# A change to a kernel

A Trainium2 kernel in Tile. Each change is traced through the code before it is run; then its result is given, and at the end why.

## The inputs

From the reference program:

~~~python
D_MODEL = 1024
BATCH = 1
SEQ = 512
DEPTH = 1
EPS = 1e-6
D_FF = 2816
MLA_HEADS = 8
MLA_Q_RANK = 384
MLA_KV_RANK = 256
MLA_NOPE = 64
MLA_ROPE = 32
MLA_V = 64
MLA_THETA = 10000.0
MLA_WIDTH = MLA_HEADS * MLA_V
DIL_HEADS = 8
DIL_HEAD_DIM = 64
DIL_PATTERNS = ((128, 1), (512, 4), (2048, 16))
DIL_WIDTH = DIL_HEADS * DIL_HEAD_DIM
ROPE_THETA = 500000.0
ROPE_DIM = DIL_HEAD_DIM // 4
N_BRANCH = 2
Q_BLOCK = 128
NEG = -1e30
IN_SPLITS = (MLA_Q_RANK, MLA_KV_RANK, MLA_ROPE, DIL_WIDTH, DIL_WIDTH, DIL_WIDTH, N_BRANCH * D_MODEL)
IN_DIM = int(sum(IN_SPLITS))
DEPTH_2 = 2
CHUNK = 64
N_MIXERS = 2
N_LAYERS_A = (DEPTH_2 + N_MIXERS - 1) // N_MIXERS
N_LAYERS_B = DEPTH_2 // N_MIXERS
CONV_A_WIDTH = 31
CONV_B_WIDTH = 3
N_GROUPS = 4
EXPERTS_PER_GROUP = 8
N_EXPERTS = N_GROUPS * EXPERTS_PER_GROUP
TOP_K = 2
D_EXPERT = D_MODEL // 2
ROUTE_BLOCK = 128
ALPHA = (2.0 * DEPTH_2) ** 0.25
BETA = (8.0 * DEPTH_2) ** -0.25
LN_EPS = 1e-5
_drawn_inputs = setup_inputs
def setup_inputs(seed=0):
    out = dict(first_inputs(seed))
    for name, value in second_inputs(seed + 1).items():
        if name != "x":
            out[name + "_2"] = value
    return out
def setup_inputs(seed=0):
    import zlib
    import numpy as np
    out = dict(_drawn_inputs(seed))
    spreads = {}
    factors = {'a_b_in_2': 8.0,
     'a_b_dw_2': 8.0,
     'a_ln_g_2': 8.0,
     'a_ln_b_2': 8.0,
     'a_b_out_2': 4.026,
     'ffn_ln_g_2': 2.944,
     'ffn_ln_b_2': 3.198,
     'r_b_group_2': 4.534,
     'r_b_expert_2': 5.727}
    for name, (base, spread) in spreads.items():
        noise = np.random.default_rng([zlib.crc32(name.encode()), seed]).standard_normal(out[name].shape)
        drawn = base * np.exp(spread * noise) if base else spread * noise
        out[name] = __import__('jax').numpy.asarray(drawn.astype(out[name].dtype))
    for name, factor in factors.items():
        out[name] = (out[name] * factor).astype(out[name].dtype)
    return out
~~~

## The kernel

This version passes the check below. Parts that the changes do not touch are left out, as marked.

~~~python
import math
from contextlib import ExitStack
import numpy as np
import concourse.bass as bass
import concourse.tile as tile
from concourse import mybir
from concourse.bass import ds
from concourse._compat import with_exitstack
F32 = mybir.dt.float32
F32R = mybir.dt.float32r
BF = mybir.dt.bfloat16
I32 = mybir.dt.int32
# ... lines 13 to 16 left out
P = 128
T = 512
D = 1024
DC = 8
DFF = 2816
EPS = 1e-6
# ... lines 23 to 25 left out
NSLAB = 22
# ... lines 27 to 42 left out
def layout(inp):
    r = {}
    def tiles(w, order=None, width=256):
# ... lines 46 to 75 left out
    for l in range(2):
        r[f"ada{l}"] = tiles(inp["ada_w_2"][l])
    r["a_in"], r["a_out"] = tiles(inp["a_w_in_2"][0]), tiles(inp["a_w_out_2"][0])
    r["b_in"], r["b_out"] = tiles(inp["b_w_in_2"][0]), tiles(inp["b_w_out_2"][0])
# ... lines 80 to 87 stand in the diff
    c = {}
    ident = np.eye(P, dtype=f)
    tri = np.triu(np.ones((P, P), f), 1)
    rot = np.zeros((P, P), f)
# ... lines 92 to 99 left out
    tabs = []
# ... lines 101 to 116 left out
    for r in range(P):
# ... lines 118 to 123 left out
        else:
            v[r] = (0, 0, 0, 1)
            w[r] = (0, 0, 0, 0)
    tabs += [t, u, v, w]
    eye = np.tile(np.eye(32, dtype=f), (4, 1))
    c["cst"] = np.concatenate([ident, tri, rot] + tabs + [eye], axis=1).astype(f)
    q = np.arange(T)[:, None]
    k = np.arange(T)[None, :]
    dd = np.abs(q - k)
    cnt = (dd <= 64).astype(int) + ((dd % 4 == 0) & (dd <= 256)) + ((dd % 16 == 0) & (dd <= 1024))
    mask = np.where(cnt > 0, np.log(np.maximum(cnt, 1).astype(np.float64)), NEG).astype(f)
    c["msk"] = mask
    j = np.arange(T)
    rows = np.zeros((3, T), f)
    rows[0] = j
    rows[2, :128] = (j[:128] // 64) * T + j[:128] % 64
    rows[1, :32] = np.arange(32)
    rows[1, 32:64] = np.arange(32) * T
    rows[1, 64:68] = np.arange(4)
    rows[1, 128:256] = np.arange(128)
    c["rws"] = rows
    return c
CST_W = 3 * P + 24 + 32
class Drv:
    def __init__(self, nslab):
        self.jobs = []
        self.n = nslab
    def job(self, fn, alloc=(), free=(), blocks=(), pieces=(), splits=None):
        self.jobs.append(dict(fn=fn, alloc=list(alloc), free=list(free), blocks=list(blocks), pieces=list(pieces)))
        return len(self.jobs) - 1
# ... lines 154 to 157 left out
        for j, job in enumerate(self.jobs):
# ... lines 159 to 164 left out
        for nme, b in born.items():
            for t in range(b, J):
                use[t] += 1
        for job in self.jobs:
# ... lines 169 to 171 left out
        for j, job in enumerate(self.jobs):
# ... lines 173 to 204 left out
def body(ctx, tc, A, out, stop=99, dbg=None):
    nc = tc.nc
    vec, act, pe, pool, sp = nc.vector, nc.scalar, nc.tensor, nc.gpsimd, nc.sync
    drv = Drv(NSLAB)
    S = {}
    cp = ctx.enter_context(tc.tile_pool(name="cp", bufs=1))
    slab = ctx.enter_context(tc.tile_pool(name="slab", bufs=NSLAB))
    wk = ctx.enter_context(tc.tile_pool(name="wk", bufs=8))
    sm = ctx.enter_context(tc.tile_pool(name="sm", bufs=16))
    mmp = ctx.enter_context(tc.tile_pool(name="mmp", bufs=6, space=PSUM))
    axp = ctx.enter_context(tc.tile_pool(name="axp", bufs=2, space=PSUM))
    uid = [0]
    def nm(s):
        uid[0] += 1
        return f"{s}_{uid[0]}"
    def w_(dt=F32, shape=(P, T)):
        return wk.tile(list(shape), dt, name=nm("w"), tag="w")
    def s_(n=16, dt=F32):
        return sm.tile([P, n], dt, name=nm("s"), tag="s")
    def mm_():
        return mmp.tile([P, T], F32, name=nm("mm"), tag="mm")
    def ax_():
        return axp.tile([P, T], F32, name=nm("ax"), tag="ax")
# ... lines 228 to 230 left out
        S[name] = slab.tile(list(shape), dt, name=nm(name), tag="slab")
# ... lines 232 to 239 left out
        t = slab.tile([P, 2, b["kc"], P], F32R, name=nm("hl"), tag="slab")
# ... lines 241 to 247 left out
    def piece(name, src, kc, ncols=256):
        return dict(name=name, src=src, n=kc * ncols, pat="p (k n) -> p k n", dim=dict(k=kc))
    def blk(p, kc, c0, fn=None):
# ... lines 251 to 253 left out
        for job in drv.jobs:
# ... lines 255 to 263 left out
    def gemm(blocks, xh, xl, psums):
        kc = blocks[0]["kc"]
        for k in range(kc):
            for b, ps in zip(blocks, psums):
                h, l = xh(k), xl(k)
                pe.matmul(ps, b["hi"][:, k, :], h, start=(k == 0), stop=False)
                pe.matmul(ps, b["hi"][:, k, :], l, start=False, stop=False)
                pe.matmul(ps, b["lo"][:, k, :], h, start=False, stop=(k == kc - 1))
    cst = cp.tile([P, CST_W], F32, name="cst")
    ident = cst[:, 0:P]
    tri = cst[:, P : 2 * P]
    rotm = cst[:, 2 * P : 3 * P]
    def tabc(i, j):
        o = 3 * P + 4 * i + j
        return cst[:, o : o + 1]
    onesf = cp.tile([P, P], F32, name="onesf")
    mhalf = cp.tile([P, 4], F32, name="mhalf")
    cols = cp.tile([P, NCOL], F32, name="cols")
    eye32 = cst[:, 3 * P + 24 : 3 * P + 56]
    mods = cp.tile([P, 2, 48], F32, name="mods")
    mods1 = cp.tile([P, 2, 48], F32, name="mods1")
    gb = cp.tile([P, 8], F32, name="gb")
    cact = cp.tile([P, 8], F32, name="cact")
    hpost = cp.tile([P, 16], F32, name="hpost")
    lncol = cp.tile([P, 3, 4, 8], F32, name="lncol")
# ... lines 289 to 294 left out
    def mod_cols():
        flush()
        vec.tensor_tensor(gb, mods1[:, 0, 16:24], cols[:, VOFF["a_b_out_2"] : VOFF["a_b_out_2"] + 8], ALU.mult)
        for i, (g, b, l, lm, base) in enumerate(LNS):
            gc = cols[:, VOFF[g] + 8 * l : VOFF[g] + 8 * l + 8]
            bc = cols[:, VOFF[b] + 8 * l : VOFF[b] + 8 * l + 8]
            sc, sh = mods1[:, lm, base + 8 : base + 16], mods[:, lm, base : base + 8]
            vec.tensor_tensor(lncol[:, i, 0, :], gc, sc, ALU.mult)
            vec.tensor_tensor(lncol[:, i, 1, :], bc, sc, ALU.mult)
# ... lines 304 to 311 stand in the diff
            pe.matmul(ps[:, t : t + 1], ssum[:, t * P : (t + 1) * P], onesf[:, 0:1], start=True, stop=True)
        return ps[:, 0:4]
    def bcast(c4):
        pb = ax_()
        for t in range(4):
            pe.transpose(pb[:, t * P : (t + 1) * P], c4[:, t : t + 1].to_broadcast([P, P]), ident)
        r = w_()
        act.activation(r, pb, AF.Copy)
        return r
    def rstd_cols(ssum, n, eps):
        ps = token_cols(ssum)
# ... lines 323 to 329 left out
    class Sum:
        def __init__(self, eng=None):
            self.t = None
            self.eng = eng or vec
        def add(self, x):
            if self.t is None:
                self.t = x
            else:
                n = w_()
                self.eng.tensor_tensor(n, self.t, x, op=ALU.add)
                self.t = n
# ... lines 341 to 344 left out
    def H(c):
        return S[f"h{c // 4}"][:, c % 4, :]
# ... lines 347 to 350 left out
    SH4 = (P, 4, T)
    XAL = [(f"{a}{i}", SH4, F32R) for a in ("xh", "xl") for i in (0, 1)]
    XFR = [a[0] for a in XAL]
    def prep_rms(c, g, sq):
        x = H(c)
        act.activation(XH(c), x, AF.Copy, scale=g)
        vec.scalar_tensor_tensor(XL(c), x, g, f32(XH(c)), op0=ALU.mult, op1=ALU.subtract)
# ... lines 358 to 364 left out
    st = {}
    def start():
        act.dma_start(cols, A["cols"])
        xv = A["xT"].rearrange("(c p) t -> p c t", p=P)
# ... lines 369 to 376 left out
    drv.job(start, alloc=[("h0", SH4, F32), ("h1", SH4, F32)])
    late_ = []
    def flush():
        todo = late_[:]
        late_.clear()
        for f in todo:
            f()
# ... lines 384 to 402 left out
        act.dma_start(t, bass.AP(tensor=pos.tensor, offset=pos.offset, ap=[[0, P], [1, T]]))
# ... lines 404 to 418 left out
        vec.tensor_scalar(kk, kk, M, M, op0=ALU.add, op1=ALU.subtract)
        for cc in (C1, C2, C3):
            vec.scalar_tensor_tensor(a, kk, -cc, a, op0=ALU.mult, op1=ALU.add)
        vec.tensor_scalar(a, a, tabc(i, 1), PI_LO, op0=ALU.add, op1=ALU.min)
# ... lines 423 to 532 left out
        drv.job(fn, alloc=list(alloc), free=[f"{tag}f0", f"{tag}f1"] + list(frees))
# ... lines 534 to 542 left out
    def dump(name):
        if dbg and name in dbg:
            def fn():
                for c in range(DC):
                    sp.dma_start(dbg[name][c * P : (c + 1) * P, :], H(c))
            drv.job(fn)
# ... lines 549 to 560 left out
    drv.job(first_prep, alloc=XAL)
# ... lines 562 to 572 left out
    def tblk(arr, j, kc=DC, width=256):
# ... lines 574 to 576 left out
    def gjob(bl, xh, xl, evac, alloc=(), free=()):
# ... lines 578 to 583 left out
        drv.job(fn, alloc=alloc, free=free, blocks=bl)
    def proj(js, evac, alloc=(), free=()):
        gjob([tblk("w_in", j) for j in js], XH, XL, evac, alloc, free)
    def to_tok(src, dst, j):
        pt = ax_()
# ... lines 589 to 593 left out
        vec.tensor_tensor(t, ps, st["R"], ALU.mult)
# ... lines 595 to 621 left out
            vec.tensor_tensor(t, S["tab"][:, 1 + i, :], st["R"], ALU.mult)
# ... lines 623 to 632 left out
            vec.scalar_tensor_tensor(q0, ps, sc, st["R"], op0=ALU.mult, op1=ALU.mult)
# ... lines 634 to 645 left out
            vec.tensor_tensor(t, ps, st["R"], ALU.mult)
# ... lines 647 to 675 left out
             lambda i, ps, h0=h0: vec.tensor_tensor(Qt(h0 + i), ps, S["tab"][:, i % 2, :], ALU.mult),
# ... lines 677 to 704 left out
        for kc in range(4):
# ... lines 706 to 713 left out
        vn, on = ("vd", "ob") if i < 8 else ("va", "oa")
        j = (i % 8) // 2
        po = mm_()
        for kc in range(4):
# ... lines 718 to 725 left out
    drv.job(ld_mask, alloc=[("mask", SH4, F32)])
# ... lines 727 to 753 left out
        drv.job(fn, alloc=al, free=fr)
    dump2("oah", "oah")
    dump2("obh", "obh")
    YAL = [(f"{a}{i}", SH4, F32R) for a in ("yh", "yl") for i in (0, 1)]
    YFR = [a[0] for a in YAL]
# ... lines 759 to 766 left out
        def ev_g(i, ps, c=c):
            t = w_()
            vec.tensor_tensor(t, ps, st["R"], ALU.mult)
# ... lines 770 to 783 left out
        drv.job(fn1, blocks=bl, free=["oah", "oal", "obh", "obl"] if c == 7 else [])
    def simple_out(arr, xh, xl, evac, frees, alloc):
        for a, b in ((0, 4), (4, 6), (6, 8)):
            gjob([tblk(arr, j) for j in range(a, b)], xh, xl, lambda i, ps, a=a: evac(a + i, ps),
                 alloc=alloc if a == 0 else [], free=frees if b == 8 else [])
# ... lines 789 to 794 left out
    simple_out("w_out", YH, YL, ev_mix, YFR, [("mf0", SH4, F32), ("mf1", SH4, F32)])
    post_rms("m", lambda c: col("mix_post_g", c), rms_next("ffn2_pre_g"), alloc=XAL)
    dump("h2")
# ... lines 798 to 803 stand in the diff
        drv.job(side, pieces=pc, alloc=al)
    drv.job(mod_cols)
# ... lines 806 to 809 left out
    dump("h3")
    if stop <= 3:
# ... lines 812 to 832 stand in the diff
            vec.tensor_tensor(m, v[:, 0:4], v[:, 0:4], ALU.mult)
            vec.tensor_tensor(m, v[:, 4:8], m, ALU.subtract)
# ... lines 835 to 843 stand in the diff
            (pool if c % 2 else vec).tensor_tensor(z, z, self.N, op=ALU.add)
            return z
    def CV(c):
        return S[f"cv{c // 4}"][:, c % 4, :]
    def conv_a():
# ... lines 849 to 856 left out
        drv.job(zero, alloc=[(n, (P, w), F32) for n, w in (("ua0", 1564), ("ub0", 1620), ("ua1", 1564), ("ub1", 1620))])
# ... lines 858 to 861 left out
        def conv(c):
# ... lines 863 to 875 left out
                    vec.tensor_tensor(o, o, st["ln"].sh, ALU.subtract)
# ... lines 877 to 879 left out
                vec.scalar_tensor_tensor(o, ps, b, st["ln"].sh, op0=ALU.add, op1=ALU.subtract)
                st["ln"].add(o)
        for c in range(DC + 1):
            bl = [tblk("a_in", c), tblk("a_in", 8 + c)] if c < DC else []
            def fn(c=c, bl=bl):
                if c < DC:
# ... lines 886 to 893 stand in the diff
                    act.activation(sg, ps[1], AF.Sigmoid, bias=col("a_b_in_2", 8 + c))
                    vec.scalar_tensor_tensor(u, ps[0], col("a_b_in_2", c), sg, op0=ALU.add, op1=ALU.mult)
                    taps(c)
                    for g in range(4):
                        for k in range(4):
# ... lines 899 to 901 left out
                            if (4 * g + k) % 8 < 5:
# ... lines 903 to 934 stand in the diff
            def fn(c=c, bl=bl):
                ps = [mm_() for _ in bl]
# ... lines 937 to 944 left out
                for j in (1, 2):
                    vec.scalar_tensor_tensor(o, up[:, j : j + T], col("b_w_dw_2", 8 * j + c), o, op0=ALU.mult, op1=ALU.add)
                vec.tensor_tensor(o, ps[0], o, ALU.mult)
                to_y(c, o)
# ... lines 949 to 999 stand in the diff
        W1 = wkA[:, 0:128].rearrange("p (t n) -> p t n", t=4)
# ... lines 1001 to 1003 left out
        gm, gs, gi = s_(4), s_(4), s_(4)
        vec.tensor_reduce(gm, G, axis=AX.X, op=ALU.max)
# ... lines 1006 to 1011 left out
        vec.tensor_reduce(gs, W4b, axis=AX.X, op=ALU.add)
        vec.tensor_scalar(w4, w4, 0.0, BIGI, op0=ALU.is_lt, op1=ALU.mult)
# ... lines 1014 to 1016 left out
        vec.tensor_reduce(gi, W4, axis=AX.X, op=ALU.min)
        vec.tensor_tensor(W4, i4, b3(gi, 4), ALU.not_equal)
        vec.tensor_scalar(w4, w4, NEG, None, op0=ALU.mult)
        W4x = w4.rearrange("p (t n o) -> p t n o", t=4, o=1).to_broadcast([P, 4, 4, 8])
        vec.tensor_tensor(W1.rearrange("p t (g e) -> p t g e", g=4), E.rearrange("p t (g e) -> p t g e", g=4), W4x, ALU.add)
        m1, m2, e1 = s_(4), s_(4), s_(4)
# ... lines 1023 to 1038 left out
        vec.tensor_scalar(q, e, 1.0, None, op0=ALU.add)
# ... lines 1040 to 1070 left out
        vec.tensor_scalar(fi, fl, 64.0, None, op0=ALU.is_gt)
        rb["flag"] = fi
        for i in range(4):
            pb = ax_()
# ... lines 1075 to 1091 stand in the diff
        ix = s_(1, I32)
        j1 = w_()
        for i in range(2):
            vec.scalar_tensor_tensor(j1, rw[:, i, :], sc, tokr, op0=ALU.is_equal, op1=ALU.mult, accum_out=wc[:, i : i + 1])
        vec.tensor_tensor(ix, wc[:, 0:1], wc[:, 1:2], ALU.add)
        return ix
    def slot_weight(sc):
        rw = S["rowsl"]
        wc = s_(4)
        j1 = w_()
        for i in range(2):
            vec.scalar_tensor_tensor(j1, rw[:, i, :], sc, rw[:, 2 + i, :], op0=ALU.is_equal, op1=ALU.mult,
                                     accum_out=wc[:, i : i + 1])
        vec.tensor_tensor(wc[:, 2:3], wc[:, 0:1], wc[:, 1:2], ALU.add)
        return wc[:, 2:3]
    def slot_onehot(sc, pt):
        rw = S["rowsl"]
        vec.tensor_scalar(pt, rw[:, 0, :], sc, None, op0=ALU.is_equal)
        vec.scalar_tensor_tensor(pt, rw[:, 1, :], sc, f32(pt), op0=ALU.is_equal, op1=ALU.add)
# ... lines 1111 to 1126 stand in the diff
            for ps, w in ((pg, wts[0:2]), (pu, wts[2:4])):
                for s in range(2):
                    o = k * P + 64 * s
                    pe.matmul(ps[64 * s : 64 * s + 64, :], xe[:, 1, o : o + 64], w[s][:, k4, :],
                              start=(k == 0), stop=(k == DC - 1))
    def hidden_a(pg, pu):
# ... lines 1133 to 1140 stand in the diff
        for k in range(4):
            pe.transpose(pt[:, k * P : (k + 1) * P], hd[:, k * P : (k + 1) * P], ident)
        act.activation(ht, pt, AF.Copy)
    def down(half, ht, wts, pd):
        for k2 in range(2):
            k = 2 * half + k2
            for n in range(2):
                for s in range(2):
                    pe.matmul(pd[n][64 * s : 64 * s + 64, :], ht[:, k * P + 64 * s : k * P + 64 * s + 64],
                              wts[s][:, k2, n * T : (n + 1) * T], start=(k == 0), stop=(k == 3))
    def weigh(pd, wc, ye):
        for n in range(2):
            a = slice(n * T, (n + 1) * T)
            act.activation(ye[:, 0, a], pd[n], AF.Copy, scale=wc)
            vec.scalar_tensor_tensor(ye[:, 1, a], pd[n], wc, f32(ye[:, 0, a]), op0=ALU.mult, op1=ALU.subtract)
    def combine(l, ptile, ye, each=None):
        for c in range(DC):
            py = mm_()
            for i in range(2):
                pe.matmul(py, ye[:, i, c * P : (c + 1) * P], ptile, start=(i == 0), stop=(i == 1))
            vec.scalar_tensor_tensor(H(c), py, mod(l, 40 + c, True), H(c), op0=ALU.mult, op1=ALU.add)
            if each:
# ... lines 1163 to 1169 stand in the diff
        hidden_b(hidden_a(pg, pu), ht)
    def whole_b(l, sc, ye, wd, ht):
        wc = slot_weight(sc)
        pt = w_(F32R)
        slot_onehot(sc, pt)
        pd = [mm_(), mm_()]
        for h in range(2):
            down(h, ht, wd[h], pd)
        weigh(pd, wc, ye)
        combine(l, pt, ye)
    def moe(l, last):
        eg, eu, ed = A["e_w_gate_2"][l], A["e_w_up_2"][l], A["e_w_down_2"][l]
# ... lines 1182 to 1285 stand in the diff
            for i in range(MAXB):
                vec.tensor_scalar(tmp, cum, float(i), None, op0=ALU.is_le)
# ... lines 1288 to 1290 left out
            vec.tensor_scalar(eid, eid, 31.0, None, op0=ALU.min)
            it = rows[:, 128 : 128 + MAXB]
# ... lines 1293 to 1334 stand in the diff
                    o = w_()
                    act.activation(o, z, AF.Identity, bias=col("ffn_ln_b_2", 8 + c), scale=col("ffn_ln_g_2", 8 + c))
                    sp.dma_start(out[c * P : (c + 1) * P, :], o)
                else:
                    t = w_()
                    vec.tensor_scalar(t, z, lnc(1, 0, c), lnc(1, 1, c), op0=ALU.mult, op1=ALU.add)
                    act.activation(XH(c), t, AF.Copy)
# ... lines 1342 to 1357 stand in the diff
    "x", "positions", "ffn1_pre_g", "ffn1_post_g", "ffn1_w_gate", "ffn1_w_up", "ffn1_w_down", "mix_pre_g", "w_in",
    "b_gate", "q_norm_g", "w_uq", "kv_norm_g", "w_uk", "w_uv", "w_branch_a", "w_branch_b", "w_out", "mix_post_g",
# ... lines 1360 to 1365 left out
def kernel(**inputs):
# ... lines 1367 to 1371 left out
    vals.update(constants())
    for n, a in vals.items():
# ... lines 1374 to 1380 stand in the diff
~~~

## The check

Each version is built for the chip and then run in the instruction-level simulator with its race detector on. The run must end, and the outputs must be finite and agree with the reference within bounds. A version can fail by a data race, a semaphore race, a deadlock, NaN or inf, wrong values, a read of memory that it has not written, or a refusal by the build. The simulator fills memory that was never written with NaN and refuses most reads of bytes that still belong to an earlier tile. Tile gives a tile its slot at its first write; tiles of one tag take their slots in the order in which the code first writes them, while other ready work may be reordered; a deadlock over slots is found when the kernel is built.

## Change 1, to the kernel above

~~~diff
--- before.py
+++ after.py
@@ -80,8 +80,10 @@
     rw = np.concatenate([inp["r_w_group_2"], inp["r_w_expert_2"]], axis=2)
     r["rw"] = np.ascontiguousarray(rw.reshape(2, 8, P, 36).transpose(2, 0, 1, 3))
     r["rbias"] = np.ascontiguousarray(np.concatenate([inp["r_b_group_2"], inp["r_b_expert_2"]], axis=1))
-    for n in ("e_w_gate_2", "e_w_up_2", "e_w_down_2"):
-        r[n] = np.ascontiguousarray(inp[n])
+    for n, k in (("e_w_gate_2", 4), ("e_w_up_2", 4), ("e_w_down_2", 2)):
+        w = inp[n]
+        w = w.reshape(2, 32, 2, k, P, w.shape[3])
+        r[n] = np.ascontiguousarray(w.transpose(0, 1, 2, 4, 3, 5))
     return r
 def constants():
     f = np.float32
@@ -304,8 +306,45 @@
             vec.tensor_tensor(lncol[:, i, 1, :], lncol[:, i, 1, :], sh, ALU.add)
             vec.tensor_scalar(lncol[:, i, 2, :], gc, ALPHA, None, op0=ALU.mult)
             vec.tensor_scalar(lncol[:, i, 3, :], bc, ALPHA, None, op0=ALU.mult)
+        for l in range(2):
+            gs, bs = lncol[:, 2 * l, 0, :], lncol[:, 2 * l, 1, :]
+            t = w_()[:, 0:288].rearrange("p (k n) -> p k n", k=DC)
+            ps = ax_()
+            for c in range(DC):
+                vec.tensor_scalar(t[:, c, :], rwt[:, l, c, :], bs[:, c : c + 1], None, op0=ALU.mult)
+                vec.tensor_scalar(rwt[:, l, c, :], rwt[:, l, c, :], gs[:, c : c + 1], None, op0=ALU.mult)
+            for c in range(DC):
+                pe.matmul(ps[:, 0:36], onesf, t[:, c, :], start=(c == 0), stop=(c == DC - 1))
+            for c in range(DC):
+                pe.matmul(ps[:, 64:100], onesf, rwt[:, l, c, :], start=(c == 0), stop=(c == DC - 1))
+            vec.tensor_tensor(rbt[:, l, :], ps[:, 0:36], rbt[:, l, :], ALU.add)
+            vec.tensor_copy(rut[:, l, :], ps[:, 64:100])
     def lnc(i, k, c):
         return lncol[:, i, k, c : c + 1]
+    rwt = cp.tile([P, 2, DC, 36], F32, name="rwt")
+    rbt = cp.tile([P, 2, 36], F32, name="rbt")
+    rut = cp.tile([P, 2, 36], F32, name="rut")
+    rows = cp.tile([P, 256], F32, name="rows")
+    tokr = cp.tile([P, T], F32, name="tokr")
+    rows2 = cp.tile([P, P], F32, name="rows2")
+    pcol = cp.tile([P, 32], F32, name="pcol")
+    trib = cp.tile([P, P], BF, name="trib")
+    onesb = cp.tile([P, P], BF, name="onesb")
+    def moe_consts():
+        act.dma_start(rwt, A["rw"])
+        rbs = A["rbias"]
+        act.dma_start(rbt, bass.AP(tensor=rbs.tensor, offset=rbs.offset, ap=[[0, P], [36, 2], [1, 36]]))
+        rw = A["rws"]
+        act.dma_start(rows, bass.AP(tensor=rw.tensor, offset=rw.offset + T, ap=[[0, P], [1, 256]]))
+        act.dma_start(tokr, bass.AP(tensor=rw.tensor, offset=rw.offset, ap=[[0, P], [1, T]]))
+        act.dma_start(rows2, bass.AP(tensor=rw.tensor, offset=rw.offset + 2 * T, ap=[[0, P], [1, P]]))
+        vec.tensor_copy(trib, tri)
+        vec.memset(onesb, 1.0)
+        pt = ax_()
+        pe.transpose(pt[:, 0:P], rows2, ident)
+        vec.tensor_copy(pcol[:, 0:1], pt[:, 0:1])
+        pe.transpose(pt[:, P : 2 * P], rows[:, 128:256], ident)
+        vec.tensor_copy(pcol[:, 1:2], pt[:, P : P + 1])
     def token_cols(ssum):
         ps = ax_()
         for t in range(4):
@@ -798,6 +837,7 @@
     if stop <= 2:
         run()
         return
+    drv.job(moe_consts)
     ffn("r", A["ffn2_g"], A["ffn2_u"], A["ffn2_d"])
     while sides:
         pc, side, al = take_side()
@@ -812,21 +852,32 @@
         run()
         return
     class Stat:
-        def __init__(self):
-            self.s, self.q = Sum(pool), Sum()
+        def __init__(self, on_pe=False):
+            self.on_pe = on_pe
+            self.s, self.q = Sum(pool), Sum(pool if on_pe else vec)
+            self.ps = ax_() if on_pe else None
+            self.n = 0
         def shift(self, y0):
             pb = ax_()
             pe.matmul(pb, onesf, y0, start=True, stop=True)
             self.sh = w_()
             act.activation(self.sh, pb, AF.Copy, scale=1.0 / P)
         def add(self, y):
-            self.s.add(y)
+            if self.on_pe:
+                for t in range(4):
+                    pe.matmul(self.ps[:, t : t + 1], y[:, t * P : (t + 1) * P], onesf[:, 0:1],
+                              start=(self.n == 0 and t == 0), stop=(self.n == DC - 1), skip_group_check=True)
+            else:
+                self.s.add(y)
             self.q.add(square(y))
+            self.n += 1
         def end(self):
-            ps = ax_()
+            ps = self.ps or ax_()
             for i, x in enumerate((self.s.t, self.q.t)):
-                for t in range(4):
-                    pe.matmul(ps[:, 4 * i + t : 4 * i + t + 1], x[:, t * P : (t + 1) * P], onesf[:, 0:1], start=True, stop=True)
+                if x is not None:
+                    for t in range(4):
+                        pe.matmul(ps[:, 4 * i + t : 4 * i + t + 1], x[:, t * P : (t + 1) * P], onesf[:, 0:1],
+                                  start=(not self.on_pe and i == 0 and t == 0), stop=True, skip_group_check=True)
             v = s_(8)
             vec.tensor_scalar(v, ps[:, 0:8], 1.0 / D, None, op0=ALU.mult)
             m = s_(4)
@@ -835,9 +886,11 @@
             vec.tensor_scalar(m, m, 0.0, LN_EPS, op0=ALU.max, op1=ALU.add)
             r = s_(8)
             pool.tensor_tensor(r[:, 0:4], m, mhalf, op=ALU.pow)
-            self.R = bcast(r[:, 0:4])
             vec.scalar_tensor_tensor(r[:, 4:8], v[:, 0:4], -1.0, r[:, 0:4], op0=ALU.mult, op1=ALU.mult)
-            self.N = bcast(r[:, 4:8])
+            self.r = r
+        def rows(self):
+            self.R = bcast(self.r[:, 0:4])
+            self.N = bcast(self.r[:, 4:8])
         def apply(self, c, y):
             z = w_()
             vec.tensor_tensor(z, y, self.R, ALU.mult)
@@ -886,8 +939,6 @@
                     ps = [mm_() for _ in bl]
                     gemm(bl, XH, XL, ps)
                 flush()
-                if c:
-                    conv(c - 1)
                 if c < DC:
                     s = c % 2
                     sg, u = w_(), w_()
@@ -903,32 +954,73 @@
                                 vec.tensor_copy(d, x)
                             else:
                                 act.activation(d, x, AF.Copy)
+                if c:
+                    conv(c - 1)
+                if c < DC:
                     vec.tensor_scalar(H(c), H(c), ALPHA, gb[:, c : c + 1], op0=ALU.mult, op1=ALU.add)
             drv.job(fn, blocks=bl, alloc=[("cv0", SH4, F32), ("cv1", SH4, F32)] if c == 0 else [],
                     free=XFR if c == 7 else (["ua0", "ub0", "ua1", "ub1"] if c == 8 else []))
         def ln():
             L = st["ln"]
             L.end()
+            L.rows()
             for c in range(DC):
                 z = L.apply(c, CV(c))
                 act.activation(z, z, AF.Silu, bias=col("a_ln_b_2", c), scale=col("a_ln_g_2", c))
                 to_y(c, z)
         drv.job(ln, alloc=YAL, free=["cv0", "cv1"])
+    NAT = [(f"nat{i}", (P, 2, D), F32) for i in range(2)]
     def ev_res(l):
+        def nat(t):
+            return S[f"nat{t // 2}"][:, t % 2, :]
+        def turn_rows(hf):
+            for t in range(4):
+                pt = mm_()
+                for c in range(4):
+                    pe.transpose(pt[:, c * P : (c + 1) * P], H(4 * hf + c)[:, t * P : (t + 1) * P], ident)
+                if hf:
+                    st[f"nt{t}"] = pt
+                else:
+                    act.activation(nat(t)[:, 0:T], pt, AF.Copy)
+        def router(c):
+            for t in range(4):
+                pe.matmul(st["pl"][:, t * 36 : (t + 1) * 36], H(c)[:, t * P : (t + 1) * P], rwt[:, l, c, :],
+                          start=(c == 0 and t == 0), stop=(c == DC - 1), skip_group_check=True)
         def ev(c, ps):
             vec.scalar_tensor_tensor(H(c), ps, mod(l, 16 + c, True), H(c), op0=ALU.mult, op1=ALU.add)
             if c == 0:
-                st["ln"] = Stat()
+                L = st["ln"] = Stat()
                 def first():
-                    st["ln"].shift(H(0))
+                    L.shift(H(0))
                     for k in range(DC):
-                        vec.tensor_tensor(H(k), H(k), st["ln"].sh, ALU.subtract)
+                        vec.tensor_tensor(H(k), H(k), L.sh, ALU.subtract)
                     for k in range(4):
-                        st["ln"].add(H(k))
+                        L.add(H(k))
+                    def second():
+                        st["pl"] = ax_()
+                        for k in range(4):
+                            router(k)
+                        turn_rows(0)
+                    late_.append(second)
                 late_.append(first)
             elif c >= 4:
                 st["ln"].add(H(c))
+                if c == 5:
+                    late_.append(lambda: [router(4), router(5)])
+                if c == 7:
+                    flush()
+                    router(6)
+                    router(7)
+                    turn_rows(1)
         return ev
+    def rows_out(l):
+        r = st["ln"].r
+        for t in range(4):
+            sc, b = r[:, t : t + 1], r[:, 4 + t : 5 + t]
+            nt = S[f"nat{t // 2}"][:, t % 2, :]
+            act.activation(nt[:, 0:T], nt[:, 0:T], AF.Identity, bias=b, scale=sc)
+            act.activation(nt[:, T:D], st[f"nt{t}"], AF.Identity, bias=b, scale=sc)
+            act.dma_start(hrow[l][t * P : (t + 1) * P, :], nt)
     def conv_b():
         for c in range(DC):
             bl = [tblk("b_in", 8 * i + c) for i in range(3)]
@@ -949,51 +1041,24 @@
             al = YAL + [("up_", SH4, F32), ("up2_", SH4, F32)] if c == 0 else []
             drv.job(fn, blocks=bl, alloc=al, free=(XFR + ["up_", "up2_"]) if c == 7 else [])
     HNAT = (P, 2, D)
-    def HF(c):
-        return S[f"hf{c // 4}"][:, c % 4, :]
-    rwt = cp.tile([P, 2, DC, 36], F32, name="rwt")
-    rbt = cp.tile([P, 2, 36], F32, name="rbt")
-    rows = cp.tile([P, 256], F32, name="rows")
-    tokr = cp.tile([P, T], F32, name="tokr")
-    rows2 = cp.tile([P, P], F32, name="rows2")
-    pcol = cp.tile([P, 32], F32, name="pcol")
-    trib = cp.tile([P, P], BF, name="trib")
-    onesb = cp.tile([P, P], BF, name="onesb")
-    def moe_consts():
-        act.dma_start(rwt, A["rw"])
-        rbs = A["rbias"]
-        act.dma_start(rbt, bass.AP(tensor=rbs.tensor, offset=rbs.offset, ap=[[0, P], [36, 2], [1, 36]]))
-        rw = A["rws"]
-        act.dma_start(rows, bass.AP(tensor=rw.tensor, offset=rw.offset + T, ap=[[0, P], [1, 256]]))
-        act.dma_start(tokr, bass.AP(tensor=rw.tensor, offset=rw.offset, ap=[[0, P], [1, T]]))
-        act.dma_start(rows2, bass.AP(tensor=rw.tensor, offset=rw.offset + 2 * T, ap=[[0, P], [1, P]]))
-        vec.tensor_copy(trib, tri)
-        vec.memset(onesb, 1.0)
-        pt = ax_()
-        pe.transpose(pt[:, 0:P], rows2, ident)
-        vec.tensor_copy(pcol[:, 0:1], pt[:, 0:1])
-        pe.transpose(pt[:, P : 2 * P], rows[:, 128:256], ident)
-        vec.tensor_copy(pcol[:, 1:2], pt[:, P : P + 1])
     iota32 = rows[:, 0:32]
     iotaE = rows[:, 32:64]
     iota4 = rows[:, 64:68]
     rb = {}
     dp = ctx.enter_context(tc.tile_pool(name="dp", bufs=1, space=bass.MemoryType.DRAM))
     hrow = [dp.tile([T, D], F32, name=f"hrow{l}") for l in range(2)]
-    def logits(l):
-        pl = ax_()
-        for k in range(DC):
-            for t in range(4):
-                pe.matmul(pl[:, t * 36 : (t + 1) * 36], HF(k)[:, t * P : (t + 1) * P], rwt[:, l, k, :],
-                          start=(k == 0 and t == 0), stop=(k == DC - 1), skip_group_check=True)
-        return pl
     def route(l, pl):
         def b3(ap, n):
             return ap.rearrange("p (t o) -> p t o", o=1).to_broadcast([P, 4, n])
         lg = w_()
         L = lg[:, 0:144].rearrange("p (t n) -> p t n", t=4)
-        vec.tensor_tensor(L, pl[:, 0:144].rearrange("p (t n) -> p t n", t=4),
-                          rbt[:, l : l + 1, :].to_broadcast([P, 4, 36]), ALU.add)
+        r = st["ln"].r
+        lg2 = w_()
+        L2 = lg2[:, 0:144].rearrange("p (t n) -> p t n", t=4)
+        vec.tensor_tensor(L, pl[:, 0:144].rearrange("p (t n) -> p t n", t=4), b3(r[:, 0:4], 36), ALU.mult)
+        vec.tensor_tensor(L2, rut[:, l : l + 1, :].to_broadcast([P, 4, 36]), b3(r[:, 4:8], 36), ALU.mult)
+        vec.tensor_tensor(L2, L2, rbt[:, l : l + 1, :].to_broadcast([P, 4, 36]), ALU.add)
+        vec.tensor_tensor(L, L, L2, ALU.add)
         G = L[:, :, 0:4]
         E = L[:, :, 4:36]
         wkA = w_()
@@ -1075,17 +1140,6 @@
             for t in range(4):
                 pe.transpose(pb[:, t * P : (t + 1) * P], cw[:, 4 * i + t : 4 * i + t + 1].to_broadcast([P, P]), ident)
             act.activation(S["rowsl"][:, i, :], pb, AF.Copy)
-    def to_nat(l):
-        for t in range(4):
-            nt = S[f"nat{t // 2}"][:, t % 2, :]
-            for hf in range(2):
-                pt = mm_()
-                for c in range(4):
-                    pe.transpose(pt[:, c * P : (c + 1) * P], HF(4 * hf + c)[:, t * P : (t + 1) * P], ident)
-                dst = nt.rearrange("q (k p) -> q p k", k=DC)[:, hf * 64 : hf * 64 + 64, :]
-                src = pt.rearrange("q (p k) -> q p k", k=DC)
-                act.activation(dst, src, AF.Copy)
-            act.dma_start(hrow[l][t * P : (t + 1) * P, :], nt)
     def slot_index(sc):
         rw = S["rowsl"]
         wc = s_(4)
@@ -1111,16 +1165,19 @@
     def fetch(l, ix, xx):
         pool.indirect_dma_start(out=xx[:, 0, :], out_offset=None, in_=hrow[l][:, :],
                                 in_offset=bass.IndirectOffsetOnAxis(ap=ix[:, :1], axis=0))
-    def to_xe(xx):
+    def to_xe(l, xx):
         for h in range(2):
             pt = ax_()
             for k in range(4):
                 o = (4 * h + k) * P
                 pe.transpose(pt[:, k * P : (k + 1) * P], xx[:, 0, o : o + P], ident)
-            if h:
-                vec.tensor_copy(xx[:, 1, h * T : (h + 1) * T], pt)
-            else:
-                act.activation(xx[:, 1, h * T : (h + 1) * T], pt, AF.Copy)
+            for k in range(4):
+                c = 4 * h + k
+                o, i = xx[:, 1, c * P : (c + 1) * P], pt[:, k * P : (k + 1) * P]
+                if h:
+                    vec.tensor_scalar(o, i, lnc(2 * l, 0, c), lnc(2 * l, 1, c), op0=ALU.mult, op1=ALU.add)
+                else:
+                    act.activation(o, i, AF.Identity, bias=lnc(2 * l, 1, c), scale=lnc(2 * l, 0, c))
     def gate_up(half, xe, wts, pg, pu):
         for k4 in range(4):
             k = 4 * half + k4
@@ -1133,8 +1190,7 @@
         s = w_()
         act.activation(s, pg, AF.Silu)
         hd = w_()
-        vec.tensor_tensor(hd.rearrange("q (k p) -> q p k", k=4), pu.rearrange("q (p k) -> q p k", k=4),
-                          s.rearrange("q (p k) -> q p k", k=4), ALU.mult)
+        vec.tensor_tensor(hd, pu, s, ALU.mult)
         return hd
     def hidden_b(hd, ht):
         pt = ax_()
@@ -1163,7 +1219,7 @@
                 each(c)
     def whole_a(l, sc, xx, wg, wu, ht):
         fetch(l, slot_index(sc), xx)
-        to_xe(xx)
+        to_xe(l, xx)
         pg, pu = mm_(), mm_()
         for h in range(2):
             gate_up(h, xx, wg[h] + wu[h], pg, pu)
@@ -1182,104 +1238,63 @@
         def epiece(nme, src, kc):
             return dict(name=nme, src=src, n=2048, pat="p (k n) -> p k n", dim=dict(k=kc))
         def pieces(e):
-            g = eg[e].rearrange("(p k) n -> p k n", k=8)
-            u = eu[e].rearrange("(p k) n -> p k n", k=8)
-            d = ed[e].rearrange("(p k) n -> p k n", k=4)
-            return ([epiece(f"g{l}_{e}_{h}", g[:, 4 * h : 4 * h + 4, :], 4) for h in range(2)],
-                    [epiece(f"u{l}_{e}_{h}", u[:, 4 * h : 4 * h + 4, :], 4) for h in range(2)],
-                    [epiece(f"d{l}_{e}_{h}", d[:, 2 * h : 2 * h + 2, :], 2) for h in range(2)])
+            return ([epiece(f"g{l}_{e}_{h}", eg[e][h], 4) for h in range(2)],
+                    [epiece(f"u{l}_{e}_{h}", eu[e][h], 4) for h in range(2)],
+                    [epiece(f"d{l}_{e}_{h}", ed[e][h], 2) for h in range(2)])
         def prep():
-            L = st["ln"]
-            i = 2 * l
-            L.end()
-            zs = []
+            st["ln"].end()
+            rows_out(l)
+            route(l, st["pl"])
+        def residual():
+            L, i = st["ln"], 2 * l
+            L.rows()
             for c in range(DC):
                 z = L.apply(c, H(c))
-                act.activation(HF(c), z, AF.Identity, bias=lnc(i, 1, c), scale=lnc(i, 0, c))
-                vec.tensor_scalar(H(c), z, lnc(i, 2, c), lnc(i, 3, c), op0=ALU.mult, op1=ALU.add)
-            pl = logits(l)
-            to_nat(l)
-            route(l, pl)
+                act.activation(H(c), z, AF.Identity, bias=lnc(i, 3, c), scale=lnc(i, 2, c))
         NPAIR = 16
         ET = mybir.EngineType
         ENG = (ET.PE, ET.Activation, ET.DVE, ET.Pool)
-        drv.job(prep, alloc=[("hf0", SH4, F32), ("hf1", SH4, F32), ("rowsl", SH4, F32), ("nat0", HNAT, F32), ("nat1", HNAT, F32)],
-                free=["hf0", "hf1", "nat0", "nat1"])
-        dump(f"xm{l}")
+        drv.job(prep, alloc=[("rowsl", SH4, F32)], free=["nat0", "nat1"])
         XX = [(f"xx{l}_{i}", HNAT, F32) for i in range(2)]
+        XV = [(f"xv{l}", HNAT, F32)]
         YE = [(f"ye{l}_{i}", HNAT, F32R) for i in range(2)]
         cur = [dict() for _ in range(NPAIR)]
         ex = [(pieces(2 * p), pieces(2 * p + 1)) for p in range(NPAIR)]
+        def more(c, engines=ENG[:3]):
+            for arm in tc.Switch({e: c["v"] for e in engines}, 2):
+                if arm == 1:
+                    yield
         def ahead(p):
             if p >= NPAIR:
                 return
-            sc = s_(1)
-            vec.tensor_scalar(sc, pcol[:, 0:1], float(2 * p * T), None, op0=ALU.add)
-            cur[p]["sc"] = sc
-            fetch(l, slot_index(sc), S[f"xx{l}_{p % 2}"])
+            c = cur[p]
+            c["sc"], c["sc2"] = s_(1), s_(1)
+            vec.tensor_scalar(c["sc"], pcol[:, 0:1], float(2 * p * T), None, op0=ALU.add)
+            vec.tensor_scalar(c["sc2"], pcol[:, 0:1], float(2 * p * T + 64), None, op0=ALU.add)
+            fetch(l, slot_index(c["sc"]), S[f"xx{l}_{p % 2}"])
+        def ahead2(p):
+            if p >= NPAIR:
+                return
+            c = cur[p]
+            c["v"] = nc.values_load(rb["flag"][0:1, p : p + 1], engines=ENG, min_val=0, max_val=1)
+            for _ in more(c, (ET.DVE, ET.Pool)):
+                fetch(l, slot_index(c["sc2"]), S[f"xv{l}"])
         def begin():
             ahead(0)
             ahead(1)
-            to_xe(S[f"xx{l}_0"])
-        drv.job(begin, alloc=XX + YE)
-        for p in range(NPAIR):
-            pA, pB = ex[p]
-            c = cur[p]
-            def f0(p=p, pA=pA, pB=pB, c=c):
-                c["pg"], c["pu"] = mm_(), mm_()
-                gate_up(0, S[f"xx{l}_{p % 2}"], [pA[0][0]["t"], pB[0][0]["t"], pA[1][0]["t"], pB[1][0]["t"]], c["pg"], c["pu"])
-                c["wc"] = slot_weight(c["sc"])
-                c["v"] = nc.values_load(rb["flag"][0:1, p : p + 1], engines=ENG, min_val=0, max_val=1)
-            def f1(p=p, pA=pA, pB=pB, c=c):
-                gate_up(1, S[f"xx{l}_{p % 2}"], [pA[0][1]["t"], pB[0][1]["t"], pA[1][1]["t"], pB[1][1]["t"]], c["pg"], c["pu"])
-                hd = hidden_a(c["pg"], c["pu"])
-                if p:
-                    q = cur[p - 1]
-                    combine(l, q["pt"], S[f"ye{l}_{(p - 1) % 2}"])
-                c["ht"] = w_()
-                hidden_b(hd, c["ht"])
-                c["pt"] = w_(F32R)
-                slot_onehot(c["sc"], c["pt"])
-            def m1(p=p, pA=pA, pB=pB, c=c):
-                c["ht2"] = w_()
-                c["sc2"] = s_(1)
-                vec.tensor_scalar(c["sc2"], c["sc"], 64.0, None, op0=ALU.add)
-                for arm in tc.Switch({e: c["v"] for e in ENG}, 2):
-                    if arm == 1:
-                        whole_a(l, c["sc2"], S[f"xx{l}_{p % 2}"],
-                                [[pA[0][h]["t"], pB[0][h]["t"]] for h in range(2)],
-                                [[pA[1][h]["t"], pB[1][h]["t"]] for h in range(2)], c["ht2"])
-                ahead(p + 2)
-            def f2(p=p, pA=pA, pB=pB, c=c):
-                c["pd"] = [mm_(), mm_()]
-                down(0, c["ht"], [pA[2][0]["t"], pB[2][0]["t"]], c["pd"])
-                if p + 1 < NPAIR:
-                    to_xe(S[f"xx{l}_{(p + 1) % 2}"])
-            def f3(p=p, pA=pA, pB=pB, c=c):
-                down(1, c["ht"], [pA[2][1]["t"], pB[2][1]["t"]], c["pd"])
-                weigh(c["pd"], c["wc"], S[f"ye{l}_{p % 2}"])
-            def m2(p=p, pA=pA, pB=pB, c=c):
-                for arm in tc.Switch({e: c["v"] for e in ENG[:3]}, 2):
-                    if arm == 1:
-                        whole_b(l, c["sc2"], S[f"ye{l}_{(p + 1) % 2}"],
-                                [[pA[2][h]["t"], pB[2][h]["t"]] for h in range(2)], c["ht2"])
-            drv.job(f0, pieces=[pA[0][0], pB[0][0], pA[1][0], pB[1][0]])
-            drv.job(f1, pieces=[pA[0][1], pB[0][1], pA[1][1], pB[1][1]])
-            drv.job(m1, pieces=[x for e in (pA, pB) for y in e[:2] for x in y])
-            drv.job(f2, pieces=[pA[2][0], pB[2][0]])
-            drv.job(f3, pieces=[pA[2][1], pB[2][1]])
-            drv.job(m2, pieces=[x for e in (pA, pB) for x in e[2]])
-        def rest():
+            ahead2(0)
+            to_xe(l, S[f"xx{l}_0"])
+        MAXB = 8
+        tab = {}
+        def rest_table():
             cnt = rb["cnt"]
-            nb = s_(32)
+            eid, base, cum, nb = s_(MAXB), s_(MAXB), s_(32), s_(32)
+            eidi, nbi = s_(MAXB, I32), s_(1, I32)
+            tab.update(eidi=eidi, nbi=nbi, base=base)
             vec.tensor_scalar(nb, cnt, 128.0, None, op0=ALU.is_gt)
             for i in range(2, 4):
                 vec.scalar_tensor_tensor(nb, cnt, 128.0 * i, nb, op0=ALU.is_gt, op1=ALU.add)
-            cum = s_(32)
             vec.tensor_tensor_scan(cum, onesf[:, 0:32], nb, 0.0, op0=ALU.mult, op1=ALU.add)
-            MAXB = 8
-            eid = s_(MAXB)
-            base = s_(MAXB)
             tmp = s_(32)
             exs = s_(32)
             vec.tensor_tensor(exs, cum, nb, ALU.subtract)
@@ -1293,42 +1308,91 @@
             vec.tensor_tensor(base, it, base, ALU.subtract)
             vec.tensor_scalar(base, base, 128.0, 128.0, op0=ALU.mult, op1=ALU.add)
             vec.scalar_tensor_tensor(base, eid, 512.0, base, op0=ALU.mult, op1=ALU.add)
-            eidi = s_(MAXB, I32)
             vec.tensor_copy(eidi, eid)
-            nbi = s_(1, I32)
             vec.tensor_copy(nbi, cum[:, 31:32])
-            nblk = nc.values_load(nbi[0:1, 0:1], min_val=0, max_val=MAXB)
+        def rest():
+            nblk = nc.values_load(tab["nbi"][0:1, 0:1], min_val=0, max_val=MAXB)
             with tc.For_i(0, nblk) as i:
-                e = sp.value_load(eidi[0:1, ds(i, 1)], min_val=0, max_val=31)
+                e = sp.value_load(tab["eidi"][0:1, ds(i, 1)], min_val=0, max_val=31)
                 wt = {}
-                for nme, src, kc, tot in (("g", eg, 4, 8), ("u", eu, 4, 8), ("d", ed, 2, 4)):
+                for nme, src, kc in (("g", eg, 4), ("u", eu, 4), ("d", ed, 2)):
                     for h in range(2):
                         t = slab.tile([P, 2048], F32, name=nm("lw"), tag="slab")
                         v = t.rearrange("p (k n) -> p k n", k=kc)
-                        s4 = src[ds(e, 1)].rearrange("a (p k) n -> p (a k) n", k=tot)
-                        sp.dma_start(v, s4[:, kc * h : kc * h + kc, :])
+                        sp.dma_start(v, src[ds(e, 1)].rearrange("a h p k n -> h p (a k) n")[h])
                         wt[nme, h] = v
                 bs = s_(1)
-                vec.tensor_copy(bs, base[:, ds(i, 1)])
+                vec.tensor_copy(bs, tab["base"][:, ds(i, 1)])
                 sc = s_(1)
                 vec.tensor_tensor(sc, pcol[:, 1:2], bs, ALU.add)
                 ht = w_()
                 whole_a(l, sc, S[f"xx{l}_0"], [[wt["g", h]] * 2 for h in range(2)], [[wt["u", h]] * 2 for h in range(2)], ht)
                 whole_b(l, sc, S[f"ye{l}_0"], [[wt["d", h]] * 2 for h in range(2)], ht)
         LW = [(f"lw{l}{i}_", (P, 2048), F32) for i in range(6)]
-        drv.job(rest, alloc=LW, free=[a[0] for a in LW] + ["rowsl"] + [a[0] for a in XX])
+        drv.job(begin, alloc=XX + XV + YE)
+        drv.job(residual)
+        dump(f"xm{l}")
+        for p in range(NPAIR):
+            pA, pB = ex[p]
+            c = cur[p]
+            def gu_w(h, pA=pA, pB=pB):
+                return [pA[0][h]["t"], pB[0][h]["t"], pA[1][h]["t"], pB[1][h]["t"]]
+            def f0(p=p, c=c, gu_w=gu_w):
+                c["pg"], c["pu"] = mm_(), mm_()
+                gate_up(0, S[f"xx{l}_{p % 2}"], gu_w(0), c["pg"], c["pu"])
+                c["pg2"], c["pu2"] = mm_(), mm_()
+                for _ in more(c):
+                    to_xe(l, S[f"xv{l}"])
+                    gate_up(0, S[f"xv{l}"], gu_w(0), c["pg2"], c["pu2"])
+                c["wc"] = slot_weight(c["sc"])
+            def f1(p=p, c=c, gu_w=gu_w):
+                gate_up(1, S[f"xx{l}_{p % 2}"], gu_w(1), c["pg"], c["pu"])
+                hd = hidden_a(c["pg"], c["pu"])
+                c["ht2"] = w_()
+                for _ in more(c):
+                    gate_up(1, S[f"xv{l}"], gu_w(1), c["pg2"], c["pu2"])
+                    hidden_b(hidden_a(c["pg2"], c["pu2"]), c["ht2"])
+                if p:
+                    combine(l, cur[p - 1]["pt"], S[f"ye{l}_{(p - 1) % 2}"])
+                c["ht"] = w_()
+                hidden_b(hd, c["ht"])
+                c["pt"] = w_(F32R)
+                slot_onehot(c["sc"], c["pt"])
+                ahead(p + 2)
+                ahead2(p + 1)
+            def f2(p=p, pA=pA, pB=pB, c=c):
+                c["pd"] = [mm_(), mm_()]
+                down(0, c["ht"], [pA[2][0]["t"], pB[2][0]["t"]], c["pd"])
+                if p + 1 < NPAIR:
+                    to_xe(l, S[f"xx{l}_{(p + 1) % 2}"])
+            def f3(p=p, pA=pA, pB=pB, c=c):
+                down(1, c["ht"], [pA[2][1]["t"], pB[2][1]["t"]], c["pd"])
+                weigh(c["pd"], c["wc"], S[f"ye{l}_{p % 2}"])
+            def m2(p=p, pA=pA, pB=pB, c=c):
+                for _ in more(c):
+                    whole_b(l, c["sc2"], S[f"ye{l}_{(p + 1) % 2}"], [[pA[2][h]["t"], pB[2][h]["t"]] for h in range(2)], c["ht2"])
+            drv.job(f0, pieces=[pA[0][0], pB[0][0], pA[1][0], pB[1][0]])
+            drv.job(f1, pieces=[pA[0][1], pB[0][1], pA[1][1], pB[1][1]])
+            if p == 1:
+                drv.job(lambda: rest_table())
+            if p == NPAIR - 1:
+                drv.job(lambda: rest(), alloc=LW, free=[a[0] for a in LW])
+            drv.job(f2, pieces=[pA[2][0], pB[2][0]])
+            drv.job(f3, pieces=[pA[2][1], pB[2][1]])
+            drv.job(m2, pieces=[x for e in (pA, pB) for x in e[2]])
         def tail():
-            L = st["ln"] = Stat()
+            L = st["ln"] = Stat(True)
             def each(c):
                 if c == 0:
                     L.shift(H(0))
                 vec.tensor_tensor(H(c), H(c), L.sh, ALU.subtract)
                 L.add(H(c))
             combine(l, cur[NPAIR - 1]["pt"], S[f"ye{l}_{(NPAIR - 1) % 2}"], each)
-        drv.job(tail, free=[a[0] for a in YE])
+        drv.job(tail, free=["rowsl"] + [a[0] for a in XX + XV + YE])
         def ffn_ln():
             L = st["ln"]
             L.end()
+            L.rows()
             for c in range(DC):
                 z = L.apply(c, H(c))
                 if last:
@@ -1342,16 +1406,15 @@
                     vec.tensor_tensor(XL(c), t, f32(XH(c)), ALU.subtract)
                     act.activation(H(c), z, AF.Identity, bias=lnc(1, 3, c), scale=lnc(1, 2, c))
         drv.job(ffn_ln, alloc=[] if last else XAL)
-    drv.job(moe_consts)
     conv_a()
-    simple_out("a_out", YH, YL, ev_res(0), YFR, [])
+    simple_out("a_out", YH, YL, ev_res(0), YFR, NAT)
     moe(0, False)
     dump("x0")
     if stop <= 5:
         run()
         return
     conv_b()
-    simple_out("b_out", YH, YL, ev_res(1), YFR, [])
+    simple_out("b_out", YH, YL, ev_res(1), YFR, NAT)
     moe(1, True)
     run()
 _INS = [
@@ -1374,7 +1437,7 @@
         arrays[f"in_{n}_dram"] = a
         aps[n] = nc.dram_tensor(f"in_{n}_dram", a.shape, mybir.dt.from_np(a.dtype), kind="ExternalInput").ap()
     out = nc.dram_tensor("out_0_dram", _SHAPE, F32, kind="ExternalOutput").ap()
-    with tile.TileContext(nc) as tc:
+    with tile.TileContext(nc, schedule_with_timeline_sim=True) as tc:
         body(tc, aps, out)
     r = run_bass_kernel_spmd(nc, [arrays], core_ids=[0])
     return np.ascontiguousarray(r.results[0]["out_0_dram"].T)[None]
~~~

### Trace

1. Hunks in order.
- `layout`: expert weights become `(l, e, h, p, k, n)`.
- `mod_cols`: scales `rwt` in place, fills `rut`, adds to `rbt`; one `w`, one `ax` bank for each layer.
- The constant tiles and `moe_consts` move earlier; `rut` adds 288 B per partition.
- `Stat`: optional sums on PE, one `start` per bank, `end` split from `rows`.
- `conv_a`: `conv(c - 1)` moves after the taps of `c`.
- `ev_res`: router and row transposes move here; `nat0`, `nat1` are allocated at the output projection.
- `route`: normalisation applied to logits.
- `to_xe`: the affine; `hidden_a`: natural order.
- `moe`: second-half work splits into Switch arms in `f0`, `f1`, `m2`; new `xv`; `rest` is split and moved before the last `f2`.
- `TileContext` gets `schedule_with_timeline_sim=True`.

2. Weight order. `w.reshape(2, 32, 2, k, P, ...)` makes row = (h*k_count + k)*128 + p: 2*4*128 = 1024 for gate/up, 2*2*128 = 512 for down. `turn_rows` writes feature chunk 4*hf + c at column (4*hf + c)*128, and `to_xe` transposes chunk 4*h + k at that offset. `gate_up` reads chunk k = 4*half + k4 against `w[s][:, k4, :]`. For k = 5 both are features 640..767. `hd` is now natural, so `hidden_b` chunk k pairs with `down`'s k = 2*half + k2. `rest` selects `[h]` after `"a h p k n -> h p (a k) n"` with a = 1, the same block. All users changed together.

3. Algebra of the router. z = r*H + n with n = -mean*r, and `r[:, 4:8]` holds n. The old input was gs*z + bs. The logit is r*(H·gsW) + n*sum(gsW) + sum(bsW) + bias. `mod_cols` computes `t` from `rwt` before scaling it, c by c; the first matmul group gives sum(bsW), the second sum(gsW). `route` multiplies `pl` by `r[:, 0:4]`, `rut` by `r[:, 4:8]`, and adds `rbt`. The terms match; `lncol[:, 2 * l, ...]` is the index `prep` used before, i = 2*l.

4. Does the second group at `ps[:, 64:100]` destroy `ps[:, 0:36]`? Its `start` clears the bank's bits but not data, as the Trainium skill's PSUM page states, and the first group is complete by then. Both ranges are read afterwards intact. Each DVE op takes one PSUM input; `rbt` is SBUF.

5. Are `rwt` and `rbt` loaded when `mod_cols` touches them? `drv.job(moe_consts)` precedes `ffn("r", ...)` and `drv.job(mod_cols)` follows it. Tile orders the ACT-queue DMA before the DVE accesses. `ident` and `tri` are parts of `cst`, already used earlier in the kernel.

6. `Stat` bits. Off PE: only i = 0, t = 0 has `start`; columns 1..7 then find clear bits and overwrite. On PE: n = 0, t = 0 clears; t = 1..3 overwrite; n = 1..7 accumulate into columns 0..3. In `end`, `self.s.t` is None, so columns 4..7 are written once without `start`, onto bits clear since the first. `v` reads columns 0..7, all written. `shift` takes the other `ax` slot and releases it, so two suffice.

7. Late functions. `c == 0` queues `first`. `flush` copies and clears before calling, so `second`, appended by `first`, waits for a later flush. Expected trip: job 2 runs `first`, its evacuations do chunks 4 and 5 and queue routers 4, 5; job 3 runs `second` (routers 0..3, `turn_rows(0)`), then routers 4, 5; at c = 7 another `flush`, then routers 6, 7. `gjob`'s own flush is in left-out lines. If it ran only later, `first` might be late; its earlier form needed the same flush before chunk 4's `add`, since `st["ln"].add(H(c))` would otherwise start without `shift`. Router 0 is first on `pl`, so its `start` precedes the rest.

8. PSUM slots there. In job 3 two `mm` slots hold the projection; `turn_rows(0)` uses the remaining four and evacuates. `turn_rows(1)` keeps four until `rows_out`; two are free and the projection's are released by its evacuation. `pl` holds one `ax` until `route`'s first read; `Stat.end` takes the other. No later owner is needed to release an earlier one. ACT reads `st[f"nt{t}"]` in PSUM and writes SBUF, legal.

9. Convolution move. `u` and the diagonals of c go to parity s = c % 2 while `conv(c - 1)` uses the other parity, with `ua0/ub0` and `ua1/ub1` allocated. Trip c = 0 has no conv; c = 8 has only conv(7), before job 8 frees those buffers. `H(c)` scaling is independent. Holds for the printed part.

10. Conditional second half. `ahead2(p)` loads `v` and fetches into `xv` under `(ET.DVE, ET.Pool)`; `f0` and `f1` read `xv` under the same flag value on PE, ACT, DVE. Does an untaken arm leave an unwritten `xv` read? No: both arms use `c["v"]`. Is `xv` overwritten early? `ahead2(p + 1)` follows the `f1(p)` arm with the last `gate_up` on `xv`. p = 0: begin fetches; p = 15: `ahead2(16)` returns. The arm engines cover their instructions: vec plus the Pool DMA in one, pe/act/vec in the others. Tile generates semaphores across the arms.

11. Pair buffers. `ahead(p + 2)` rewrites `xx[p % 2]` after `gate_up(1)` in `f1(p)`. `m2(p)` uses `ye[(p + 1) % 2]`, combined already in `f1(p)`. For `rest` at p = 15: `ye0` was combined for pair 14 in `f1(15)`, `xx0` is finished, `f3` writes `ye1`, and `m2(15)` uses `ye0` only after `rest`. `rowsl` lives to `tail`.

12. Could slots deadlock? `mm` in `f0`/`f1`: pg, pu, pg2, pu2 are four, leaving two for `combine`. Slots come from a free pool, so an older `pt(p - 1)` does not block a newer `w`: live at `f1` are that `pt`, hd, ht2 and arm-local s and hd, five of 8, before `combine` releases it.

13. `s` at `rest_table` (after `f1(1)`): flag, cnt, wc(1), sc2(1), and sc, sc2 of pairs 2 and 3 make 8. The table adds nb, cum, exs, tmp, eid, base, then eidi, nbi: 16 even with no release, the pool's 16; nb, exs and tmp have finished before the last writes. `slot_index` temporaries end with their fetch, whose buffers are already released. It closes narrowly. `r` lives through `route`, adding one slot; `route`'s own peak is partly left out.

14. Slabs at `rest`: h0, h1, rowsl, two xx, xv, two ye = 8, LW 6, last down pieces 4, total 18 of 22. `f0` and `f1` now own all uses of gate and up pieces, so nothing reads a freed one.

15. Weighing. No fault is found. The riskiest new access is `xv`, written in one Switch arm and read in two others; the common `c["v"]` and the order of `ahead2(p + 1)` after `f1(p)`'s arm close it. Remaining doubt lies with hidden `route` slots and the new context argument, neither showing a failure. The forecast is a pass.

Verdict before the run: it passes the check (chance of passing: 77 in 100).

### Result

The version deadlocked.

~~~text
DeadlockException: Deadlock detected!
Tile w_2678_15624 (needed by I-15584, BassTileLoopBlock from kernel.py::1315) is waiting for a slot of tag 'w' of pool 'wk' (bufs=8); only 3 of that tag's slots are held (by w_2652_15500, w_2664_15560, w_2666_15567), but this control-flow block can't start until as many are free as its body uses.
If the tiles on a line above must be live at the same time, raise bufs= for their tag or give some of them another tag.
  line 1440, in kernel: with tile.TileContext(nc, schedule_with_timeline_sim=True) as tc:
~~~

## Trying a fix

The message names the loop block at line 1315, the `For_i` of `rest`, which may start only when as many `w` slots are free as its body uses. The 3 held are `ht2`, `ht` and `pt` of pair 15, made in `f1`: `m2`, `f2` with `f3`, and `tail` still need them. Of bufs=8, 5 remain. The body makes six `w` tiles: `ht`, `j1` in `slot_index`, `s` and `hd` in `hidden_a`, `j1` in `slot_weight`, and `pt`. The line that places `rest` at `p == NPAIR - 1`, before `f2`, set this off; formerly only `pt` was pending there. The held tiles are released only by work after the loop. A repair must save one slot. Writing the product over `s` does so without moving `rest` or spending SBUF on a ninth buffer.

~~~diff
--- before.py
+++ after.py
@@ -1190,7 +1190,6 @@
         s = w_()
         act.activation(s, pg, AF.Silu)
-        hd = w_()
-        vec.tensor_tensor(hd, pu, s, ALU.mult)
-        return hd
+        vec.tensor_tensor(s, pu, s, ALU.mult)
+        return s
     def hidden_b(hd, ht):
         pt = ax_()
~~~

The body now makes five `w` tiles and five slots are free, so the loop can start; both layers share the count. The product reads and writes `s` element for element with one PSUM input, as other printed lines work in place, and `f1` and its arm also need one slot fewer. The fit is exact, with no spare. A fault after the loop, or a routing choice changed by the reordered logits, could still show, but a pass is likelier. Chance of passing: 73 in 100.

The patched version passed the check.

The run confirms that five `w` tiles in the loop body fit beside the three held ones; it was in the simulator, not on a chip. The patch cures the fault for the check, adds no wait between engines and keeps the change whole. It gives up only the separate `hd` tile. No slot is spare; `slot_index` could lend one by writing its discarded `j1` into the loop's `ht`.

## Why change 1 failed

The deciding rule is the message's own: a control-flow block starts only when the slots that its body uses are free together, so the six `w` tiles of this body, which need not all be live at once, still asked for six free slots. With five free the six-tile body failed and the five-tile body passed. This is not a plain count for every tag: the body makes twelve `mm` tiles over six slots. Before the change `rest` followed `m2`, which left seven `w` slots free.

On a chip. The build stops while the instructions are being ordered, so no program exists and nothing reaches a chip.

The trace in hindsight. Step 12 is where it went wrong: "live at `f1` are that `pt`, hd, ht2 and arm-local s and hd, five of 8". That count holds at `f1`, the arm's own tiles included, but the `w` slots in use were added up nowhere else. It never carried `ht`, `pt` and `ht2` to the place where `rest` now stands. Steps 11 and 14 did visit that place, but checked `xx0`, `ye0` and 18 of 22 slabs, not tag `w`. Step 15's "No fault is found" and its forecast of a pass rest on that gap: it left doubt only about `route` and the context argument, not about this loop.

The assumption left unchecked was that a loop body takes its slots as straight code does. Step 8's remark that no later owner is needed to release an earlier one concerned PSUM and does not extend to this loop. The patched version saves one tile in `hidden_a`, whose `s` and `hd` step 12 counted in `f1`'s arm but no step counted in the loop.

To carry over. When a control-flow block, such as this `For_i`, stands between a tile's write and its last read, add the slots held across the block to those its body uses, tag by tag, and compare the sum with `bufs`. A body that makes more tiles of a tag than `bufs` can still pass, as `mm` shows here; the danger is in slots held by tiles whose last read comes after the block. Count the tiles made inside called helpers too.
